# A change to a kernel

A Trainium2 kernel in raw Bass. Each change is traced through the code before it is run; then its result is given, and at the end why.

## The inputs

From the reference program:

~~~python
D_MODEL = 2048
BATCH = 1
SEQ = 256
DEPTH = 1
DEC_BATCH = 8
DEC_SEQ = 8
PAST_LEN = 256
PAGE_SIZE = 128
HEAD_DIM = 128
NSA_HEADS = 8
NSA_KV_HEADS = 2
NSA_GROUP = NSA_HEADS // NSA_KV_HEADS
CMP_LEN = 32
CMP_STRIDE = 16
SEL_BLOCK = 64
SEL_TOP_N = 16
WINDOW = 512
FORCE_BONUS = 1.0e4
MOBA_HEADS = 4
MOBA_BLOCK = 256
MOBA_TOP_K = 3
MEM_HEADS = 4
N_MEM = 256
NSA_Q_BLOCK = 64
MOBA_Q_BLOCK = 32
NSA_WIDTH = NSA_HEADS * HEAD_DIM
NSA_KV_WIDTH = NSA_KV_HEADS * HEAD_DIM
MOBA_WIDTH = MOBA_HEADS * HEAD_DIM
MEM_WIDTH = MEM_HEADS * HEAD_DIM
N_BRANCH = 3
IN_SPLITS = (NSA_WIDTH, 2 * NSA_KV_WIDTH, 2 * NSA_KV_WIDTH, 2 * NSA_KV_WIDTH, 3 * NSA_HEADS, NSA_WIDTH,
             MOBA_WIDTH, 2 * MOBA_WIDTH, MOBA_WIDTH, MEM_WIDTH, MEM_WIDTH, N_BRANCH * D_MODEL)
IN_WIDTH = sum(IN_SPLITS)
RMS_EPS = 1e-6
NEG_INF = -1e30
kernel_name = 'hybrid_nsa_moba_memory_step'
_drawn_inputs = setup_inputs
def setup_inputs(seed: int = 0) -> dict:
    key = jax.random.key(seed)
    ks = jax.random.split(key, 24)
    f32 = jnp.float32
    n_pages = PAST_LEN // PAGE_SIZE
    n_pool = (5 * DEC_BATCH * n_pages + 3) // 4
    win_rows = min(WINDOW, PAST_LEN)
    def nrm(k, shape, scale):
        return jax.random.normal(k, shape, f32) * scale
    page_table = jax.random.permutation(ks[0], n_pool)[:DEC_BATCH * n_pages].reshape(DEC_BATCH, n_pages).astype(jnp.int32)
    return {
        'x_prompt': nrm(ks[1], (BATCH, SEQ, D_MODEL), 1.0),
        'x_sample': nrm(ks[2], (DEC_BATCH, DEC_SEQ, D_MODEL), 1.0),
        'cache_cmp_kv': nrm(ks[3], (DEPTH, n_pool, PAGE_SIZE, 2, NSA_KV_HEADS, HEAD_DIM), 1.0),
        'cache_sel_kv': nrm(ks[4], (DEPTH, n_pool, PAGE_SIZE, 2, NSA_KV_HEADS, HEAD_DIM), 1.0),
        'cache_moba_kv': nrm(ks[5], (DEPTH, n_pool, PAGE_SIZE, 2, MOBA_HEADS, HEAD_DIM), 1.0),
        'cache_win_kv': nrm(ks[6], (DEPTH, DEC_BATCH, win_rows, 2, NSA_KV_HEADS, HEAD_DIM), 1.0),
        'cache_mem_kv': nrm(ks[7], (DEPTH, DEC_BATCH, N_MEM, 2, MEM_HEADS, HEAD_DIM), 1.0),
        'page_table': page_table,
        'mem_prompt': nrm(ks[8], (BATCH, N_MEM, D_MODEL), 1.0),
        'norm_g': 1.0 + nrm(ks[9], (DEPTH, D_MODEL), 0.1),
        'w_in': nrm(ks[10], (DEPTH, D_MODEL, IN_WIDTH), D_MODEL ** -0.5),
        'phi_pos': nrm(ks[11], (DEPTH, 2, CMP_LEN, HEAD_DIM), 0.1),
        'phi_w1': nrm(ks[12], (DEPTH, 2, CMP_LEN, HEAD_DIM, HEAD_DIM), (CMP_LEN * HEAD_DIM) ** -0.5),
        'phi_w2': nrm(ks[13], (DEPTH, 2, HEAD_DIM, HEAD_DIM), HEAD_DIM ** -0.5),
        'mem_norm_g': 1.0 + nrm(ks[14], (DEPTH, D_MODEL), 0.1),
        'w_mem_kv': nrm(ks[15], (DEPTH, D_MODEL, 2 * MEM_WIDTH), D_MODEL ** -0.5),
        'w_br_nsa': nrm(ks[16], (DEPTH, NSA_WIDTH, D_MODEL), NSA_WIDTH ** -0.5),
        'w_br_moba': nrm(ks[17], (DEPTH, MOBA_WIDTH, D_MODEL), MOBA_WIDTH ** -0.5),
        'w_br_mem': nrm(ks[18], (DEPTH, MEM_WIDTH, D_MODEL), MEM_WIDTH ** -0.5),
        'w_out': nrm(ks[19], (DEPTH, D_MODEL, D_MODEL), D_MODEL ** -0.5),
        'final_norm_g': 1.0 + nrm(ks[20], (D_MODEL,), 0.1),
    }
def setup_inputs(seed=0):
    import zlib
    import numpy as np
    out = dict(_drawn_inputs(seed))
    spreads = {}
    factors = {'phi_pos': 5.805}
    for name, (base, spread) in spreads.items():
        noise = np.random.default_rng([zlib.crc32(name.encode()), seed]).standard_normal(out[name].shape)
        drawn = base * np.exp(spread * noise) if base else spread * noise
        out[name] = jnp.asarray(drawn.astype(out[name].dtype))
    for name, factor in factors.items():
        out[name] = (out[name] * factor).astype(out[name].dtype)
    return out
~~~

## The kernel

This version passes the check below. Parts that the changes do not touch are left out, as marked.

~~~python
import numpy as np
import concourse.bass as bass
from concourse import mybir
from contextlib import ExitStack
P = 128
D_MODEL, SEQ, DEC_BATCH, DEC_SEQ, PAST, PAGE = 2048, 256, 8, 8, 256, 128
HD, NSA_H, GROUPS, MOBA_H, MEM_H, N_MEM = 128, 8, 2, 4, 4, 256
REP = NSA_H // GROUPS
CMP_LEN, CMP_STRIDE = 32, 16
N_CMP = SEQ // CMP_STRIDE - 1
EPS = 1e-6
NEG = -1e30
KB = D_MODEL // P
N_SMP = DEC_BATCH * DEC_SEQ
TOK = SEQ + N_SMP
HEADS = NSA_H + MOBA_H + MEM_H
PAGES = PAST // PAGE
KEYS_S = PAST + DEC_SEQ
SEQS = DEC_BATCH + 1
SCALE = HD ** -0.5
W_CMP, W_SEL, W_WIN, W_GN = 1024, 1536, 2048, 2560
W_ZN, W_QB, W_KB, W_ZB, W_QM, W_ZM, W_GM = 2584, 3608, 4120, 5144, 5656, 6168, 6680
# ... lines 23 to 28 stand in the diff
ALU = mybir.AluOpType
ACT = mybir.ActivationFunctionType
AX = mybir.AxisListType.X
class Chain:
    def __init__(self, eng, sem):
        self.eng, self.sem, self.n, self.reg, self.per, self.at = eng, sem, 0, None, 0, 0
    def loop(self, reg, per):
        self.reg, self.per, self.at = reg, per, 0
# ... lines 37 to 39 left out
        self.reg, self.at = None, 0
    def add(self, ins):
        self.at += 1
        ins.then_inc(self.sem, 1)
        return self.n + self.at if self.reg is None else self.reg * self.per + (self.n + self.at)
    def wait(self, mark):
        self.eng.wait_ge(self.sem, mark)
    def link(self, ins):
        self.wait(self.add(ins))
    def settle(self):
        self.n, self.at = self.n + self.at, 0
def build(nc, A):
    ctx = ExitStack()
    with ctx:
        def sem(name):
            return ctx.enter_context(nc.semaphore(name))
        BASE = 16512
        LIMIT = 229344
        ctx.enter_context(nc.sbuf_tensor("arena", [P, (LIMIT - BASE) // 4 - 64], f32))
        top = [BASE]
        def at(name, shape, dt, offset):
            size = 4 * int(np.prod(shape[1:]))
            assert offset % 32 == 0 and offset + size <= LIMIT - 64, (name, offset, size)
            return nc.alloc_sbuf_tensor_at(name, shape, dt, offset=offset)
        def fixed(name, shape, dt=f32):
            t = at(name, shape, dt, top[0])
            top[0] += -(-4 * int(np.prod(shape[1:])) // 32) * 32
            return t
        raw = fixed("raw", [P, 2, KB, P])
        w_hi = fixed("w_hi", [P, 2, KB, P], f32r)
        w_lo = fixed("w_lo", [P, 2, KB, P], f32r)
        h_hi = fixed("h_hi", [P, KB, TOK], f32r)
        h_lo = fixed("h_lo", [P, KB, TOK], f32r)
        ident = fixed("ident", [P, P])
        ones = fixed("ones", [P, P])
        gains = fixed("gains", [P, 3, KB])
# ... lines 76 to 85 left out
        st = fixed("st", [P, 16])
# ... lines 87 to 94 left out
        F = top[0]
        Z_, O_, Q_, K_, V_, G_ = F, F + 20480, F + 40960, F + 61440, F + 81920, F + 94208
        x_t = at("x_t", [P, KB, TOK], f32, Z_)
# ... lines 98 to 111 left out
        inv_m = at("inv_m", [P, N_MEM], f32, G_ + 7168)
        w_gn = at("w_gn", [P, KB, NGP], f32, G_ + 8192)
        fold = at("fold", [P, NGP], f32, G_ + 10240)
        hx = at("hx", [P, 2, 288], f32, G_ + 7168)
        he = at("he", [P, 2, 288], f32, G_ + 9472)
        z_t = at("z_t", [P, HEADS, TOK], f32, Z_)
        o_t = at("o_t", [P, HEADS, TOK], f32, O_)
# ... lines 119 to 126 stand in the diff
        p_x = fixed("p_x", [P, 2, SEQ])
        assert top[0] <= K_ + 4 * 4 * TOK
        top[0] = G_ + 4608
        pt_ab = fixed("pt_ab", [P, 2, 512])
        pt_x = fixed("pt_x", [P, 2, SEQ])
        vc_g = fixed("vc_g", [P, P])
        z_tmp = fixed("z_tmp", [P, TOK])
        p_c = at("p_c", [P, 2, P], f32, Z_ + 15 * 4 * TOK)
        top[0] = K_
# ... lines 136 to 143 left out
        top[0] = V_
# ... lines 145 to 149 left out
        top[0] = G_
# ... lines 151 to 156 left out
        top[0] = G_ + 4608
        vs_new = fixed("vs_new", [P, 8 * P])
        ptb = [fixed(f"ptb{n}", [P, 3, P]) for n in range(2)]
        top[0] = used_up
        oz = fixed("oz", [P, 2, TOK])
        g12 = fixed("g12", [P, 2, 2, TOK])
        assert top[0] <= F
# ... lines 164 to 175 stand in the diff
        vnew_dram = nc.dram_tensor("vnew_scratch", [N_SMP, 8 * P], f32, kind="Internal").ap()
        def two(name):
            return [sem(f"{name}{u}") for u in range(2)]
        raw_ready, hi_ready, lo_ready, mm_done, w_free = [two(n) for n in ("raw_ready", "hi_ready", "lo_ready", "mm_done", "w_free")]
        v_out, g12_rdy = two("v_out"), two("g12_rdy")
        m_in, x_in, raw0_in, raw1_in = [[sem(f"{name}{n}") for n in range(4)] for name in ("m_in", "x_in", "raw0_in", "raw1_in")]
        v_raw_in = [sem(f"v_raw_in{n}") for n in range(4)]
        v_hi_rdy, v_lo_rdy = sem("v_hi_rdy"), sem("v_lo_rdy")
        (gains_in, ones_rdy, wg0_rdy, hi1_rdy, lo1_rdy, x_squared, m_squared, x_summed, m_summed, ss_done, rms_v, rms_r, hi_x, lo_x, hi_m, lo_m, gn_in, gn_rdy, gn_done, gn_copied,
         consts_in, g_turned, g_tanh, g_rows, pages_in, cmp_in, pos_in, own_cmp, hid_x, hid_e, hid_rdy, kc_done,
         kc_rdy, v_turned, v_rows_rdy, kv_out, gate_wr, gate_rd, vnew_wr, win_wr) = [sem(n) for n in (
             "gains_in ones_rdy wg0_rdy hi1_rdy lo1_rdy x_squared m_squared x_summed m_summed ss_done rms_v rms_r hi_x lo_x hi_m lo_m gn_in gn_rdy gn_done gn_copied "
             "consts_in g_turned g_tanh g_rows pages_in cmp_in pos_in own_cmp hid_x hid_e hid_rdy kc_done "
             "kc_rdy v_turned v_rows_rdy kv_out gate_wr gate_rd vnew_wr win_wr").split()]
        (s_ready, vc_rdy, max_rdy, exp_done, p_ready, pt_ready, pt_copied, o_ready, o_copied, z_rdy, z_tanh, z_done, g0_rdy,
         smp_saved, pt_win_copied) = [sem(n) for n in ("s_ready vc_rdy max_rdy exp_done p_ready pt_ready pt_copied o_ready "
                                        "o_copied z_rdy z_tanh z_done g0_rdy smp_saved pt_win_copied").split()]
        (b_staged, kt_in, vs_in, bs_ready, bvc_rdy, bmax_rdy, bexp_done, bp_ready, bpt_ready, bpt_copied, brow_ready,
# ... lines 194 to 205 stand in the diff
            flat = p_x[:].rearrange("p q n -> p (q n)")
            if i >= MOBA_H:
                return p_x[:, q, :]
            return flat[:, P:3 * P] if q else flat[:, 0:P]
        @block.sync
        def _(sp):
            def weight_tile(u, j):
                sp.wait_ge(lo_ready[u], j + 1)
# ... lines 214 to 220 left out
            def memory_rows(n):
                sp.dma_start(m_t[:, 4 * n:4 * n + 4, :], A["m_t"][:, 4 * n:4 * n + 4, :]).then_inc(m_in[n], 16)
            def page_of(b, n):
                return sp.value_load(pages[0:1, b * PAGES + n:b * PAGES + n + 1], min_val=0, max_val=A["n_pool"] - 1)
            def compression_page(b, n):
                page = page_of(b, n)
                for c in range(2):
                    sp.dma_start(cmp_t[:, c, 2 * b:2 * b + 2, n * PAGE:(n + 1) * PAGE],
                                 A["cmp_pages"][bass.ds(page, 1), c, :, :, :].rearrange("a p g r -> p (a g) r")).then_inc(cmp_in, 16)
            for u in range(2):
                sp.sem_inc(raw_ready[u], 16)
            sp.dma_start(gains[:], A["gains"]).then_inc(gains_in, 16)
            for n in range(4):
                sp.dma_start(raw[:, 0, 4 * n:4 * n + 4, :].rearrange("p k c -> p (k c)"),
                             A["stream"][0, :, 4 * n * P:(4 * n + 4) * P]).then_inc(raw0_in[n], 16)
# ... lines 236 to 268 left out
            def load_values(b):
                for n in range(PAGES):
                    page = page_of(b, n)
                    sp.dma_start(vs_sel[:, n, :], A["sel_v"][bass.ds(page, 1)].rearrange("a p c -> p (a c)")).then_inc(vs_in, 16)
                    sp.dma_start(vs_moba[:, n, :], A["moba_v"][bass.ds(page, 1)].rearrange("a p c -> p (a c)")).then_inc(vs_in, 16)
                sp.dma_start(vs_win[:], A["win_v"][b].rearrange("n p c -> p n c")).then_inc(vs_in, 16)
                sp.dma_start(vs_mem[:], A["mem_v"][b].rearrange("n p c -> p n c")).then_inc(vs_in, 16)
                sp.dma_start(vs_new[0:DEC_SEQ, :], vnew_dram[b * DEC_SEQ:(b + 1) * DEC_SEQ, :]).then_inc(vs_in, 16)
            for i in range(NSA_H):
                weight_tile(1, J_Z + i + 1)
                if i == NSA_H - 1:
                    sp.wait_ge(o_ready, NSA_H)
                    sp.wait_ge(vnew_wr, 16)
                    sp.wait_ge(new_zero, 1)
                    load_values(0)
                weight_tile(0, J_Z + i + 2)
                if i == NSA_H - 2:
                    sp.wait_ge(s_ready, 3 * NSA_H)
                    sp.wait_ge(kv_out, 32)
                    sp.wait_ge(smp_saved, 2)
                    load_keys(0)
                if i == NSA_H - 1:
                    sp.wait_ge(bs_ready, 3)
                    load_keys(1)
            for b in range(DEC_BATCH):
                weight_tile(1, J_G0 + b + 1)
                if b + 1 < DEC_BATCH:
                    sp.wait_ge(brow_ready, b + 1)
                    load_values(b + 1)
                weight_tile(0, J_G0 + b + 2)
                if b + 2 < DEC_BATCH:
                    sp.wait_ge(bs_ready, 3 * (b + 2))
# ... lines 301 to 311 stand in the diff
                pool.sem_inc(v_out[u], 16)
            pool.dma_start(w_gn[:], A["w_gn"]).then_inc(gn_in, 16)
            pool.dma_start(fold[:], A["fold"]).then_inc(gn_in, 16)
            pool.wait_ge(mm_done[1], 4)
            pool.dma_start(pages[:], A["page_table"]).then_inc(pages_in, 16)
            for dst, name in ((w_phi2, "phi_w2"), (dist, "dist"), (mask_cmp, "mask_cmp"),
                              (vis_cmp, "vis_cmp"), (slopes, "slopes"), (ident, "ident")):
                pool.dma_start(dst[:], A[name]).then_inc(consts_in, 16)
# ... lines 320 to 332 left out
            for u in range(2):
                pool.wait_ge(mm_done[u], J_MEM + 5)
            pool.dma_start(cmp_t[:, :, 2 * SEQS, :], A["phi_pos"]).then_inc(pos_in, 16)
            for u in range(2):
                pool.wait_ge(w_free[u], J_CMP + 2 + 1)
            pool.dma_start(A["mem_out"][0:4].rearrange("t p c -> p t c"), kv_t[:, 12:16, 0:N_MEM]).then_inc(kv_out, 16)
            pool.dma_start(A["kv_out"][0:12].rearrange("t p c -> p t c"), kv_t[:, 0:12, :]).then_inc(kv_out, 16)
            for u in range(2):
                pool.wait_ge(w_free[u], J_V + 1)
            nc.gpsimd.tensor_copy(q_smp[:].rearrange("p b h t -> p h b t"), q_t[:, :, SEQ:TOK].rearrange("p h (b t) -> p h b t", t=DEC_SEQ)).then_inc(smp_saved, 1)
            nc.gpsimd.tensor_copy(k_smp[:], kv_t[:, 4:12, SEQ:TOK]).then_inc(smp_saved, 1)
# ... lines 344 to 346 left out
            for dst, name in ((bias_nsa, "bias_nsa"), (bias_moba, "bias_moba")):
                pool.dma_start(dst[:], A[name]).then_inc(bias_in, 16)
# ... lines 349 to 351 left out
            for b in range(DEC_BATCH):
# ... lines 353 to 355 left out
                nc.gpsimd.tensor_copy(kt_nsa[:, :, PAST:KEYS_S], k_smp[:, 0:4, cols]).then_inc(b_staged, 1)
                nc.gpsimd.tensor_copy(kt_moba[:, :, PAST:KEYS_S], k_smp[:, 4:8, cols]).then_inc(b_staged, 1)
                nc.gpsimd.tensor_copy(qb_pad[:, :, 0:DEC_SEQ], q_smp[:, b, NSA_H:HEADS, :]).then_inc(b_staged, 1)
                if b == 0:
                    pool.wait_ge(o_ready, NSA_H)
                    nc.gpsimd.memset(vs_new[:], 0.0).then_inc(new_zero, 1)
            for n in range(DEC_BATCH):
                pool.wait_ge(mm_done[1], J_MRG + 2 * n + 2)
# ... lines 364 to 382 stand in the diff
                pool.wait_ge(v_out[u], 16 * 7)
        @block.scalar
        def _(act):
            def split_hi(u, j):
                act.wait_ge(raw_ready[u], j * 16 + 16)
                act.wait_ge(mm_done[u], j + 1)
                nc.scalar.activation(w_hi[:, u], raw[:, u], ACT.Copy).then_inc(hi_ready[u], 1)
            act.sem_inc(v_rows_rdy, 2)
            for n in range(4):
                act.dma_start(x_t[:, 4 * n:4 * n + 2, :], A["x_t"][:, 4 * n:4 * n + 2, :]).then_inc(x_in[n], 16)
            for n in range(4):
                act.dma_start(raw[:, 1, 4 * n:4 * n + 4, :].rearrange("p k c -> p (k c)"),
                              A["stream"][1, :, 4 * n * P:(4 * n + 4) * P]).then_inc(raw1_in[n], 16)
            def high_part(hi, x, gain, n, done):
                for kb in range(4 * n, 4 * n + 4):
                    nc.scalar.activation(hi[:, kb, :], x[:, kb, :], ACT.Identity, scale=gains[:, gain, kb:kb + 1]).then_inc(done, 1)
            def square(sq, x, n, done):
                nc.scalar.activation(sq[:, 4 * n:4 * n + 4], x[:, 4 * n:4 * n + 4], ACT.Square).then_inc(done, 1)
# ... lines 401 to 406 left out
            for n in range(4):
                act.wait_ge(raw1_in[n], 16)
                nc.scalar.activation(w_hi[:, 1, 4 * n:4 * n + 4], raw[:, 1, 4 * n:4 * n + 4], ACT.Copy).then_inc(hi1_rdy, 1)
# ... lines 410 to 496 left out
            def sample_exps(b):
                act.wait_ge(bmax_rdy, b * 3 + 1)
                nc.scalar.activation(pb_nsa[:, 0:KEYS_S], pb_nsa[:, 0:KEYS_S], ACT.Exp, bias=nmx[:, 0:1], accum_out=sums[:, 0:1]).then_inc(bexp_done, 1)
                nc.scalar.activation(pb_nsa[0:64, 288:288 + N_CMP], S0[0:64, 272:272 + N_CMP], ACT.Exp, bias=nmx[0:64, 1:2],
                                     accum_out=sums[0:64, 1:2]).then_inc(bexp_done, 1)
# ... lines 502 to 527 left out
            def gate0_tile(u, b):
                split_hi(u, b + (J_G0 + 1))
                act.wait_ge(w_free[u], b + (J_G0 + 2))
                nc.scalar.activation(g0_t[:, b * 2 + u, :], g0_t[:, b * 2 + u, :], ACT.Tanh, scale=0.5).then_inc(g0_rdy, 1)
            for b in range(DEC_BATCH):
# ... lines 533 to 536 left out
                nc.scalar.activation(o_win[:], OB[:, 64:P], ACT.Copy).then_inc(bo_copied, 1)
                nc.scalar.activation(o_t[:, NSA_H:HEADS, SEQ + b * DEC_SEQ:SEQ + (b + 1) * DEC_SEQ],
                                     OB[:, P:3 * P].rearrange("p (h t) -> p h t", t=32)[:, :, 0:DEC_SEQ], ACT.Copy).then_inc(bo_copied, 1)
                gate0_tile(1, b)
            def oz_high(h0, h1):
                for h in range(h0, h1):
                    act.wait_ge(oz_rdy, h + 1)
                    nc.scalar.activation(oz_hi[:, h, :], oz[:, h % 2, :], ACT.Copy).then_inc(oz_hi_rdy, 1)
            oz_high(0, 4)
            for k in range(KB // 2):
                for br in range(2):
                    for u in range(2):
                        split_hi(u, k * 3 + (J_MRG + br + 1))
                        act.wait_ge(w_free[u], k * 3 + (J_MRG + br + 2))
                        nc.scalar.activation(g12[:, u, br, :], g12[:, u, br, :], ACT.Tanh, scale=0.5).then_inc(g12_rdy[u], 1)
                        if k == 0 and br * 2 + u < 3:
                            oz_high(4 + 4 * (br * 2 + u), 8 + 4 * (br * 2 + u))
                for u in range(2):
# ... lines 555 to 565 stand in the diff
            def split_lo(u, j):
                dve.wait_ge(hi_ready[u], j + 1)
                nc.vector.tensor_tensor(w_lo[:, u], raw[:, u], w_hi[:, u].bitcast(f32), ALU.subtract).then_inc(lo_ready[u], 1)
            for u in range(2):
                dve.sem_inc(lo_ready[u], 1)
                dve.sem_inc(w_free[u], 1)
            dve.sem_inc(hi_ready[0], 1)
            dve.sem_inc(lo_ready[0], 1)
            dve.sem_inc(mrg_lo_rdy, 1)
            nc.vector.memset(ones[:], 1.0).then_inc(ones_rdy, 1)
            def root_input(n, total, v_sem):
                nc.vector.tensor_scalar(rt[:, 0, 0:n], total, 1.0 / D_MODEL, EPS, ALU.mult, ALU.add).then_inc(v_sem, 1)
            def inverse_root(n, out, r_sem, count):
                v, t, y = rt[:, 0, 0:n], rt[:, 1, 0:n], out[:, 0:n]
                dve.wait_ge(r_sem, count)
# ... lines 581 to 585 left out
            def low_part(lo, x, hi, gain, n, ready, done):
                for kb in range(4 * n, 4 * n + 4):
                    dve.wait_ge(ready, kb + 1)
                    nc.vector.scalar_tensor_tensor(lo[:, kb, :], x[:, kb, :], gains[:, gain, kb:kb + 1], hi[:, kb, :].bitcast(f32),
                                                   ALU.mult, ALU.subtract).then_inc(done, 1)
            def key_tile(n, bk, j):
                dve.wait_ge(mm_done[n % 2], j + 2)
                nc.vector.tensor_tensor(kv_t[:, 4 + n, :], bk[:, 0:TOK], inv[:], ALU.mult).then_inc(w_free[n % 2], 1)
# ... lines 594 to 677 left out
            for k in range(2):
                for u in range(2):
# ... lines 680 to 682 left out
                    rows = kv_t[:, 2 * k + u, 0:SEQ].rearrange("p (g n s) -> p g s n", g=PAGES, s=CMP_STRIDE)
# ... lines 684 to 697 left out
            def hidden_in(c):
                bk = (S0, S1)[c]
# ... lines 700 to 817 left out
            def z_gated(u, i):
                slot = z_t[:, i * 2 + u, :]
# ... lines 820 to 864 left out
            def oz_split(h0, h1):
                for h in range(h0, h1, 2):
                    for u in range(2):
                        if h:
                            dve.wait_ge(oz_lo_rdy, h + u - 1)
                        nc.vector.scalar_tensor_tensor(oz[:, u, :], o_t[:, h + u, :], 0.5, z_t[:, h + u, :], ALU.mult,
                                                       ALU.mult).then_inc(oz_rdy, 1)
                    for u in range(2):
                        dve.wait_ge(oz_hi_rdy, h + u + 1)
                        nc.vector.tensor_tensor(oz_lo[:, h + u, :], oz[:, u, :], oz_hi[:, h + u, :].bitcast(f32),
                                                ALU.subtract).then_inc(oz_lo_rdy, 1)
            dve.wait_ge(o_copied, NSA_H)
            dve.wait_ge(bo_copied, 3 * DEC_BATCH)
            oz_split(0, 4)
            for k in range(KB // 2):
                for br in range(2):
                    for u in range(2):
                        dve.wait_ge(mm_done[u], k * 3 + (J_MRG + br + 2))
                        nc.vector.tensor_tensor(g12[:, u, br, :], W[u][:, 0:TOK], inv[:], ALU.mult).then_inc(w_free[u], 1)
# ... lines 884 to 886 left out
                for u in range(2):
                    banks = ((S0, S1, S2), (P0, P1, OB))[u]
                    dve.wait_ge(mm_done[u], k * 3 + (J_MRG + 4))
                    dve.wait_ge(g0_rdy, KB)
                    dve.wait_ge(g12_rdy[u], k * 2 + 2)
                    dve.wait_ge(mrg_lo_rdy, k * 2 + (u + 1))
                    nc.vector.scalar_tensor_tensor(bt[:, 0, :], g0_t[:, k * 2 + u, :], 1.0, banks[0][:, 0:TOK], ALU.add, ALU.mult)
                    ch.link(nc.vector.scalar_tensor_tensor(bt[:, 1, :], g12[:, u, 0, :], 1.0, banks[1][:, 0:TOK], ALU.add, ALU.mult))
                    nc.vector.scalar_tensor_tensor(bt[:, 2, :], g12[:, u, 1, :], 1.0, banks[2][:, 0:TOK], ALU.add,
                                                   ALU.mult).then_inc(w_free[u], 1)
                    ch.link(nc.vector.tensor_tensor(bt[:, 0, :], bt[:, 0, :], bt[:, 1, :], ALU.add))
                    dve.wait_ge(w_free[u], k * 3 + (J_MRG + 4))
# ... lines 899 to 939 stand in the diff
                pe.sem_inc(mm_done[u], 1)
            def part(u, j, hi, lo, n, kbs, out=None, first=0, last=KB - 1, spare=False):
                if kbs[0] == 0:
                    pe.wait_ge(lo_ready[u], j + 2)
                    if not spare:
                        pe.wait_ge(w_free[u], j + 1)
                out = W[u] if out is None else out
                for kb in kbs:
                    nc.tensor.matmul(out[:, 0:n], w_hi[:, u, kb, :], hi[:, kb, :], start=(kb == first), stop=False)
                    nc.tensor.matmul(out[:, 0:n], w_hi[:, u, kb, :], lo[:, kb, :], start=False, stop=False)
                    mm = nc.tensor.matmul(out[:, 0:n], w_lo[:, u, kb, :], hi[:, kb, :], start=False, stop=(kb == last))
                if kbs[-1] == KB - 1:
                    mm.then_inc(mm_done[u], 1)
            ALL, PART_A, PART_B, PART_C = range(KB), range(0, 5), range(5, 10), range(10, KB)
# ... lines 954 to 961 left out
            for kb in range(KB):
                if kb % 4 == 0:
                    pe.wait_ge(x_in[kb // 4], 32)
                    pe.wait_ge(wg0_rdy, kb // 4 + 1)
                mm = nc.tensor.matmul(W[0][:, 0:TOK], raw[:, 0, kb, :], x_t[:, kb, :], start=(kb == 0), stop=(kb == KB - 1))
            mm.then_inc(mm_done[0], 1)
# ... lines 968 to 1053 left out
            def prompt_scores(i):
# ... lines 1055 to 1057 left out
                c0 = N_CMP + P
# ... lines 1059 to 1067 left out
                c1 = P if i < MOBA_H else SEQ
# ... lines 1069 to 1073 left out
            def prompt_turn(i):
# ... lines 1075 to 1087 left out
                else:
                    for kb in range(2):
                        for q in range(2):
                            c0 = P * (kb ^ (1 - q))
# ... lines 1092 to 1115 left out
            def sample_scores(b):
# ... lines 1117 to 1129 left out
                for g in range(GROUPS):
                    h0 = (b * 2 + g) * N_CMP
# ... lines 1132 to 1206 left out
            for k in range(KB // 2):
# ... lines 1208 to 1210 left out
                for u in range(2):
                    banks = ((S0, S1, S2), (P0, P1, OB))[u]
                    j = k * 3 + (J_MRG + 2)
                    for bk, h0, h1 in ((banks[0], 0, 8), (banks[1], 8, 12), (banks[2], 12, 16)):
                        if k == 0 and u == 0:
                            for h in range(h0, h1, 2):
                                pe.wait_ge(oz_lo_rdy, h + 2)
# ... lines 1218 to 1243 stand in the diff
    a = {k: np.asarray(v) for k, v in inputs.items()}
    n_pool = a["cache_sel_kv"].shape[1]
    def tiles(m, c0, n):
        return m[:, c0:c0 + n * P].reshape(KB, P, n, P).transpose(2, 1, 0, 3).reshape(n, P, KB * P)
    w_in = a["w_in"][0]
    w_br = np.concatenate([a["w_br_nsa"][0], a["w_br_moba"][0], a["w_br_mem"][0]], 0)
    sel, win, mob = tiles(w_in, W_SEL, 4), tiles(w_in, W_WIN, 4), tiles(w_in, W_KB, 8)
    g = tiles(w_in, W_GM, 48)
    br = tiles(w_br, 0, KB)
    merge = [x for k in range(KB // 2) for x in (g[16 + 2 * k:18 + 2 * k], g[32 + 2 * k:34 + 2 * k], br[2 * k:2 * k + 2])]
    w_q = np.concatenate([tiles(w_in, 0, 8), tiles(w_in, W_QB, 4), tiles(w_in, W_QM, 4)], 0)
    phi = a["phi_w1"][0].reshape(2, 2, CMP_STRIDE, HD, HD).transpose(0, 1, 3, 2, 4).reshape(4, P, KB * P)
# ... lines 1256 to 1262 stand in the diff
    def keys_t(x):
        return x.transpose(0, 3, 2, 1)
    q, s = np.arange(SEQ)[:, None], np.arange(SEQ)[None, :]
    dist = np.where(s <= q, s - q, NEG).astype(np.float32)
    dist = np.concatenate([dist[:P, P:], dist[:P, :P], dist[P:]], 1)
    ends = np.arange(N_CMP) * CMP_STRIDE + CMP_LEN - 1
    seen = ends[None, :] <= np.arange(SEQ)[:, None]
# ... lines 1270 to 1283 left out
    w_gn = np.zeros((P, KB, NGP), np.float32)
    w_gn[:, :, :NG] = w_in[:, W_GN:W_GN + NG].reshape(KB, P, NG).transpose(1, 0, 2)
    pos = np.zeros((P, 2, PAST), np.float32)
    pos[:, :, :CMP_LEN] = a["phi_pos"][0].transpose(2, 0, 1)
    host = {
        "w_gn": w_gn, "fold": np.tile(np.eye(NGP, dtype=np.float32), (P // NGP, 1)),
        "stream": stream,
# ... lines 1291 to 1296 stand in the diff
        "cmp_pages": cmp_c.transpose(0, 2, 4, 3, 1).reshape(n_pool, 2, HD, GROUPS, PAGE // CMP_STRIDE, CMP_STRIDE
                                                            ).swapaxes(4, 5).reshape(n_pool, 2, HD, GROUPS, PAGE),
        "sel_k": keys_t(sel_c[:, :, 0]), "sel_v": sel_c[:, :, 1].reshape(n_pool, PAGE, -1),
        "moba_k": keys_t(moba_c[:, :, 0]), "moba_v": moba_c[:, :, 1].reshape(n_pool, PAGE, -1),
        "win_k": keys_t(win_c[:, :, 0]), "win_v": win_c[:, :, 1].reshape(DEC_BATCH, 2, P, -1),
        "mem_k": keys_t(mem_c[:, :, 0]), "mem_v": mem_c[:, :, 1].reshape(DEC_BATCH, 2, P, -1),
        "cache_win": win_c.reshape(DEC_BATCH, PAST, -1),
# ... lines 1304 to 1310 stand in the diff
        arrays["in_" + name] = np.ascontiguousarray(v)
        A[name] = nc.dram_tensor("in_" + name, v.shape, mybir.dt.from_np(v.dtype), kind="ExternalInput").ap()
    for name, shape in out_shapes.items():
# ... lines 1314 to 1320 stand in the diff
        both = np.stack([kv[:, ks], kv[:, vs]], 1)
        return both[:SEQ][None, None], both[SEQ:].reshape(1, DEC_BATCH, DEC_SEQ, 2, -1, HD)
    cmp_p, cmp_s = pick([0, 1], [2, 3])
    sel_p, sel_s = pick([4, 5], [12, 13])
    win_p, win_s = pick([6, 7], [14, 15])
    mob_p, mob_s = pick([8, 9, 10, 11], [16, 17, 18, 19])
    win_all = np.concatenate([res["out_win_old"].reshape(1, DEC_BATCH, PAST, 2, GROUPS, HD), win_s], 2)
# ... lines 1328 to 1330 left out
    return tuple(np.ascontiguousarray(v) for v in out)
~~~

## The check

Each version is built for the chip and then run in the instruction-level simulator with its race detector on. The run must end, and the outputs must be finite and agree with the reference within bounds. A version can fail by a data race, a semaphore race, a deadlock, NaN or inf, wrong values, a read of memory that it has not written, or a refusal by the build. The simulator fills memory that was never written with NaN and refuses most reads of bytes that still belong to an earlier tile.

## Change 1, to the kernel above

~~~diff
--- before.py
+++ after.py
@@ -23,6 +23,7 @@
 NG = 3 * NSA_H
 J_K, J_MEM, J_CMP, J_Q, J_PHI, J_V, J_Z, J_G0, J_MRG, J_OUT, J_END = 0, 4, 8, 10, 16, 20, 24, 32, 40, 64, 72
 NGP = 32
+OC = 512
 f32 = mybir.dt.float32
 f32r = mybir.dt.float32r
 i32 = mybir.dt.int32
@@ -119,8 +120,8 @@
         g0_t = at("g0_t", [P, KB, TOK], f32, Q_)
         oz_hi = at("oz_hi", [P, HEADS, TOK], f32r, Z_)
         oz_lo = at("oz_lo", [P, HEADS, TOK], f32r, O_)
-        mrg_hi = at("mrg_hi", [P, KB, TOK], f32r, K_)
-        mrg_lo = at("mrg_lo", [P, KB, TOK], f32r, K_ + 20480)
+        mrg = at("mrg", [P, KB, 2 * TOK], f32r, K_)
+        mrg_hi = mrg[:, :, 0:TOK]
         top[0] = K_
         p_sel = fixed("p_sel", [P, 384])
         p_win = fixed("p_win", [P, 384])
@@ -164,12 +165,13 @@
         top[0] = K_ + 40960
         bt = fixed("bt", [P, 3, TOK])
         top[0] = Z_
-        y_t = fixed("y_t", [P, KB, TOK])
-        y_out = fixed("y_out", [P, KB, TOK])
-        y_sq = fixed("y_sq", [P, 2, TOK])
-        y_ss = fixed("y_ss", [P, TOK])
-        y_last = fixed("y_last", [P, TOK])
-        y_diag = fixed("y_diag", [P, 3, P])
+        y_t = fixed("y_t", [P, 3, D_MODEL])
+        y_out = fixed("y_out", [P, 3, D_MODEL])
+        y_gain = fixed("y_gain", [P, D_MODEL])
+        y_sq = fixed("y_sq", [P, OC])
+        y_ss = fixed("y_ss", [P, 4, 3])
+        y_v3, y_m, y_f, y_tmp = [fixed(name, [P, 3]) for name in ("y_v3", "y_m", "y_f", "y_tmp")]
+        assert top[0] <= K_
         bank = [ctx.enter_context(nc.psum_tensor(f"bank{n}", [P, 512], f32)) for n in range(8)]
         W, (S0, S1, S2, P0, P1, OB) = bank[:2], bank[2:]
         gate_dram = nc.dram_tensor("gate_scratch", [N_SMP, NG], f32, kind="Internal").ap()
@@ -194,12 +196,15 @@
          brow_copied, bo_ready, bo_copied, pad_zero, new_zero, pc_zero, pb_zero, bias_in) = [
             sem(n) for n in ("b_staged kt_in vs_in bs_ready bvc_rdy bmax_rdy bexp_done bp_ready bpt_ready bpt_copied "
                              "brow_ready brow_copied bo_ready bo_copied pad_zero new_zero pc_zero pb_zero bias_in").split()]
-        (oz_rdy, oz_hi_rdy, oz_lo_rdy, mrg_rdy, mrg_hi_rdy, mrg_lo_rdy, y_in, y_sums, y_squared, y_ssd, y_v, y_r, y_turned, y_inv, y_rdy, y_wr) = [
-            sem(n) for n in ("oz_rdy oz_hi_rdy oz_lo_rdy mrg_rdy mrg_hi_rdy mrg_lo_rdy y_in y_sums y_squared y_ssd y_v y_r "
-                             "y_turned y_inv y_rdy y_wr").split()]
+        (oz_rdy, oz_hi_rdy, oz_lo_rdy, mrg_rdy, mrg_hi_rdy, mrg_lo_rdy, y_in, y_done, y_put, y_zero, y_squared, y_v, y_r, y_fac, y_gained, y_rdy, y_rdy_act, y_wr) = [
+            sem(n) for n in ("oz_rdy oz_hi_rdy oz_lo_rdy mrg_rdy mrg_hi_rdy mrg_lo_rdy y_in y_done y_put y_zero y_squared y_v y_r "
+                             "y_fac y_gained y_rdy y_rdy_act y_wr").split()]
         dve_chain = sem("dve_chain")
         carrier = sem("carrier")
         block = ctx.enter_context(nc.Block())
+        out_sets = ((W[0], W[1], S0), (S2, P0, P1))
+        rows_of = (N_SMP, P, P)
+        halves = (slice(0, N_SMP), slice(N_SMP, P))
         def one(t, idx, n=TOK, first=0):
             return t[:, bass.ds(idx, 1), first:first + n].rearrange("p a c -> p (a c)")
         def cross_rows(i, q):
@@ -301,11 +306,20 @@
                     load_keys(b + 2)
             weight_tile(1, J_MRG + 1)
             weight_tiles(J_MRG + 2, J_END)
-            for n in range(8):
-                sp.wait_ge(y_rdy, 2 * (n + 1))
-                sp.dma_start(A["y_out"][2 * n:2 * n + 2].rearrange("t p c -> p t c"),
-                             y_out[:, 2 * n:2 * n + 2, :]).then_inc(y_wr, 16)
-            sp.wait_ge(y_wr, 128)
+            half = D_MODEL // 2
+            sp.wait_ge(y_rdy, 1)
+            sp.dma_start(A["y_out"][0:P, 0:half], y_out[:, 1, 0:half]).then_inc(y_wr, 16)
+            sp.wait_ge(y_rdy_act, 1)
+            sp.dma_start(A["y_out"][SEQ:TOK], y_out[0:N_SMP, 0, :]).then_inc(y_wr, 16)
+            sp.wait_ge(y_rdy, 2)
+            sp.dma_start(A["y_out"][0:P, half:], y_out[:, 1, half:]).then_inc(y_wr, 16)
+            sp.wait_ge(y_rdy_act, 2)
+            sp.dma_start(A["y_out"][P:SEQ, 0:half], y_out[:, 2, 0:half]).then_inc(y_wr, 16)
+            for n in range(2):
+                sp.wait_ge(y_rdy, 3 + n)
+                sp.dma_start(A["y_out"][P:SEQ, half + n * OC:half + (n + 1) * OC],
+                             y_out[:, 2, half + n * OC:half + (n + 1) * OC]).then_inc(y_wr, 16)
+            sp.wait_ge(y_wr, 6 * 16)
         @block.gpsimd
         def _(pool):
             for u in range(2):
@@ -364,19 +378,11 @@
                 pool.dma_start(A["win_old"][n], A["cache_win"][n]).then_inc(win_wr, 16)
             for u in range(2):
                 pool.wait_ge(mm_done[u], J_OUT + 1)
-            pool.dma_start(y_t[:], A["x_t"]).then_inc(y_in, 16)
+            pool.dma_start(y_t[:, 1:3, :], A["x_rows"][0:SEQ].rearrange("(n p) c -> p n c", p=P)).then_inc(y_in, 16)
+            pool.dma_start(y_t[0:N_SMP, 0, :], A["x_rows"][SEQ:TOK]).then_inc(y_in, 16)
             pool.wait_ge(mrg_rdy, KB)
-            nc.gpsimd.memset(y_ss[:], 0.0).then_inc(y_sums, 1)
-            with pool.Fori(0, KB // 2 - 1) as k:
-                for u in range(2):
-                    pool.wait_ge(w_free[u], k + (J_OUT + 2))
-                    nc.gpsimd.tensor_tensor(y_sq[:, u, :], one(y_t, k * 2 + u), one(y_t, k * 2 + u), ALU.mult).then_inc(y_sums, 1)
-                    pool.wait_ge(y_sums, k * 4 + (2 * u + 2))
-                    nc.gpsimd.tensor_tensor(y_ss[:], y_ss[:], y_sq[:, u, :], ALU.add).then_inc(y_sums, 1)
-            pool.wait_ge(w_free[0], J_END + 1)
-            nc.gpsimd.tensor_tensor(y_sq[:, 0, :], y_t[:, KB - 2, :], y_t[:, KB - 2, :], ALU.mult).then_inc(y_sums, 1)
-            pool.wait_ge(y_sums, 2 * KB - 2)
-            nc.gpsimd.tensor_tensor(y_ss[:], y_ss[:], y_sq[:, 0, :], ALU.add).then_inc(y_sums, 1)
+            pool.dma_start(y_gain[:], A["gain_rows"]).then_inc(y_in, 16)
+            nc.gpsimd.memset(y_ss[:], 0.0).then_inc(y_zero, 1)
             pool.wait_ge(win_wr, 16 * DEC_BATCH)
             pool.wait_ge(kv_out, 32)
             for u in range(2):
@@ -555,11 +561,31 @@
                     split_hi(u, k * 3 + (J_MRG + 3))
                     act.wait_ge(mrg_rdy, k * 2 + u + 1)
                     nc.scalar.activation(mrg_hi[:, k * 2 + u, :], bt[:, 0, :], ACT.Copy).then_inc(mrg_hi_rdy, 1)
-            with act.Fori(0, KB // 2 - 1) as k:
-                for u in range(2):
-                    split_hi(u, k + (J_OUT + 1))
-            act.wait_ge(y_v, 1)
-            nc.scalar.activation(st[:, 3:6], st[:, 0:3], ACT.Sqrt).then_inc(y_r, 1)
+            def squared(g, n):
+                r = slice(0, rows_of[n])
+                act.wait_ge(y_put, 3 * g + n + 1)
+                act.wait_ge(y_squared, 3 * g + n)
+                nc.scalar.activation(y_sq[r, :], y_t[r, n, g * OC:(g + 1) * OC], ACT.Square,
+                                     accum_out=y_ss[r, g, n:n + 1]).then_inc(y_squared, 1)
+            def root(n0, n1, count):
+                act.wait_ge(y_v, count)
+                nc.scalar.activation(y_f[:, n0:n1], y_m[:, n0:n1], ACT.Sqrt).then_inc(y_r, 1)
+            def scaled(n, rows, c0, c1, count):
+                act.wait_ge(y_fac, count)
+                nc.scalar.activation(y_out[0:rows, n, c0:c1], y_out[0:rows, n, c0:c1], ACT.Copy, scale=y_f[0:rows, n:n + 1]).then_inc(y_rdy_act, 1)
+            act.wait_ge(y_zero, 1)
+            for t in range(2, KB):
+                split_hi(t % 2, J_OUT + t // 2)
+                if t >= 5 and t % 4 == 1:
+                    for n in range(3):
+                        squared(t // 4 - 1, n)
+            squared(3, 0)
+            squared(3, 1)
+            root(0, 2, 1)
+            act.wait_ge(y_gained, 11)
+            scaled(0, N_SMP, 0, D_MODEL, 1)
+            root(2, 3, 2)
+            scaled(2, P, 0, D_MODEL // 2, 2)
         @block.vector
         def _(dve):
             ch = Chain(dve, dve_chain)
@@ -899,41 +925,76 @@
                     nc.vector.tensor_tensor(bt[:, 0, :], bt[:, 0, :], bt[:, 2, :], ALU.add).then_inc(mrg_rdy, 1)
                     split_lo(u, k * 3 + (J_MRG + 3))
                     dve.wait_ge(mrg_hi_rdy, k * 2 + (u + 1))
-                    nc.vector.tensor_tensor(mrg_lo[:, k * 2 + u, :], bt[:, 0, :], mrg_hi[:, k * 2 + u, :].bitcast(f32),
+                    nc.vector.tensor_tensor(mrg[:, k * 2 + u, TOK:TOK + N_SMP], bt[:, 0, SEQ:TOK],
+                                            mrg[:, k * 2 + u, SEQ:TOK].bitcast(f32), ALU.subtract)
+                    nc.vector.tensor_tensor(mrg[:, k * 2 + u, TOK + N_SMP:], bt[:, 0, 0:SEQ], mrg[:, k * 2 + u, 0:SEQ].bitcast(f32),
                                             ALU.subtract).then_inc(mrg_lo_rdy, 1)
-            def out_block(u, k):
-                dve.wait_ge(mm_done[u], k + (J_OUT + 2))
-                nc.vector.scalar_tensor_tensor(one(y_t, k * 2 + u), W[u][:, 0:TOK], 0.5, one(y_t, k * 2 + u), ALU.mult,
-                                               ALU.add).then_inc(w_free[u], 1)
-            split_lo(0, J_OUT + 1)
-            dve.wait_ge(y_in, 16)
-            out_block(0, 0)
-            out_block(1, 0)
-            split_lo(1, J_OUT + 1)
-            with dve.Fori(1, KB // 2 - 1) as k:
-                for u in range(2):
-                    out_block(u, k)
-                    split_lo(u, k + (J_OUT + 1))
-            for u in range(2):
-                dve.wait_ge(mm_done[u], J_END + 1)
-                nc.vector.scalar_tensor_tensor(y_t[:, KB - 2 + u, :], W[u][:, 0:TOK], 0.5, y_t[:, KB - 2 + u, :], ALU.mult,
-                                               ALU.add).then_inc(w_free[u], 1)
-            dve.wait_ge(w_free[1], J_END + 1)
-            nc.vector.tensor_tensor(y_last[:], y_t[:, KB - 1, :], y_t[:, KB - 1, :], ALU.mult).then_inc(y_squared, 1)
-            v, y, t = st[:, 0:3], st[:, 3:6], st[:, 6:9]
-            dve.wait_ge(y_ssd, 1)
-            nc.vector.tensor_scalar(v, S0[:, 0:3], 1.0 / D_MODEL, EPS, ALU.mult, ALU.add).then_inc(y_v, 1)
+            def out_sample(g):
+                bk = out_sets[g % 2][0]
+                slot = y_t[0:N_SMP, 0, g * OC:(g + 1) * OC]
+                dve.wait_ge(y_done, 2 * g + 1)
+                ch.link(nc.vector.scalar_tensor_tensor(slot, bk[halves[0], :], 0.5, slot, ALU.mult, ALU.add))
+                nc.vector.scalar_tensor_tensor(slot, bk[halves[1], :], 0.5, slot, ALU.mult, ALU.add).then_inc(y_put, 1)
+            def out_prompt(g, n):
+                slot = y_t[:, n, g * OC:(g + 1) * OC]
+                if n == 1:
+                    dve.wait_ge(y_done, 2 * g + 2)
+                else:
+                    dve.wait_ge(mm_done[1], J_OUT + 2 * g + 3)
+                nc.vector.scalar_tensor_tensor(slot, out_sets[g % 2][n][:], 0.5, slot, ALU.mult, ALU.add).then_inc(y_put, 1)
+            def gained_rows(g, n):
+                r, c = slice(0, rows_of[n]), slice(g * OC, (g + 1) * OC)
+                dve.wait_ge(y_put, 3 * g + n + 1)
+                nc.vector.tensor_tensor(y_out[r, n, c], y_t[r, n, c], y_gain[r, c], ALU.mult).then_inc(y_gained, 1)
+            def mean(n0, n1):
+                nc.vector.scalar_tensor_tensor(y_m[:, n0:n1], y_ss[:, 3, n0:n1], 1.0 / D_MODEL, y_v3[:, n0:n1], ALU.mult, ALU.add).then_inc(y_v, 1)
+            def newton(n0, n1):
+                v, y, t = y_m[:, n0:n1], y_f[:, n0:n1], y_tmp[:, n0:n1]
+                ch.link(nc.vector.reciprocal(y, y))
+                ch.link(nc.vector.scalar_tensor_tensor(t, y, -0.5, y, ALU.mult, ALU.mult))
+                ch.link(nc.vector.tensor_tensor(t, t, v, ALU.mult))
+                nc.vector.scalar_tensor_tensor(y, t, 1.5, y, ALU.add, ALU.mult).then_inc(y_fac, 1)
+            def scaled(n, c0, c1):
+                nc.vector.tensor_scalar_mul(y_out[:, n, c0:c1], y_out[:, n, c0:c1], y_f[:, n:n + 1]).then_inc(y_rdy, 1)
+            for t in range(2, KB):
+                if t >= 5 and t % 4 == 1:
+                    g = t // 4 - 1
+                    if g == 0:
+                        dve.wait_ge(y_in, 48)
+                    out_sample(g)
+                    out_prompt(g, 1)
+                    out_prompt(g, 2)
+                split_lo(t % 2, J_OUT + t // 2)
+                if t >= 5 and t % 4 == 1:
+                    for n in range(3):
+                        gained_rows(g, n)
+            dve.wait_ge(y_squared, 9)
+            ch.link(nc.vector.tensor_tensor(y_v3[:], y_ss[:, 0, :], y_ss[:, 1, :], ALU.add))
+            ch.link(nc.vector.tensor_tensor(y_v3[:], y_v3[:], y_ss[:, 2, :], ALU.add))
+            ch.link(nc.vector.tensor_scalar(y_v3[:], y_v3[:], 1.0 / D_MODEL, EPS, ALU.mult, ALU.add))
+            out_sample(3)
+            gained_rows(3, 0)
+            out_prompt(3, 1)
+            gained_rows(3, 1)
+            dve.wait_ge(y_squared, 11)
+            mean(0, 2)
             dve.wait_ge(y_r, 1)
-            ch.link(nc.vector.reciprocal(y, y))
-            ch.link(nc.vector.scalar_tensor_tensor(t, y, -0.5, y, ALU.mult, ALU.mult))
-            ch.link(nc.vector.tensor_tensor(t, t, v, ALU.mult))
-            ch.link(nc.vector.scalar_tensor_tensor(y, t, 1.5, y, ALU.add, ALU.mult))
-            for n in range(3):
-                nc.vector.tensor_scalar_mul(y_diag[:, n, :], ident[:], st[:, 3 + n:4 + n]).then_inc(y_turned, 1)
-            dve.wait_ge(y_inv, 1)
-            for kb in range(KB):
-                nc.vector.scalar_tensor_tensor(y_out[:, kb, :], y_t[:, kb, :], gains[:, 2, kb:kb + 1], S1[:, 0:TOK],
-                                               ALU.mult, ALU.mult).then_inc(y_rdy, 1)
+            newton(0, 2)
+            dve.wait_ge(y_fac, 1)
+            dve.wait_ge(y_gained, 11)
+            scaled(1, 0, D_MODEL // 2)
+            out_prompt(3, 2)
+            last = slice(3 * OC, D_MODEL)
+            dve.wait_ge(y_put, 12)
+            ch.link(nc.vector.tensor_tensor_reduce(out=y_out[:, 2, last], in0=y_t[:, 2, last], in1=y_t[:, 2, last], scale=1.0, scalar=0.0,
+                                                   op0=ALU.mult, op1=ALU.add, accum_out=y_ss[:, 3, 2:3]))
+            mean(2, 3)
+            scaled(1, D_MODEL // 2, D_MODEL)
+            dve.wait_ge(y_r, 2)
+            newton(2, 3)
+            dve.wait_ge(y_fac, 2)
+            scaled(2, D_MODEL // 2, 3 * OC)
+            nc.vector.scalar_tensor_tensor(y_out[:, 2, last], y_t[:, 2, last], y_f[:, 2:3], y_gain[:, last], ALU.mult, ALU.mult).then_inc(y_rdy, 1)
         @block.tensor
         def _(pe):
             for u in range(2):
@@ -1218,26 +1279,38 @@
                                 part(u, j, oz_hi, oz_lo, TOK, range(h, h + 2), bk, h0, h1 - 1)
                         else:
                             part(u, j, oz_hi, oz_lo, TOK, range(h0, h1), bk, h0, h1 - 1)
-            pe.wait_ge(mrg_lo_rdy, KB)
-            part(0, J_OUT, mrg_hi, mrg_lo, TOK, range(0, KB - 1))
-            pe.wait_ge(mrg_lo_rdy, KB + 1)
-            part(0, J_OUT, mrg_hi, mrg_lo, TOK, range(KB - 1, KB))
-            part(1, J_OUT, mrg_hi, mrg_lo, TOK, ALL)
-            with pe.Fori(1, KB // 2) as k:
-                for u in range(2):
-                    part(u, k + J_OUT, mrg_hi, mrg_lo, TOK, ALL)
-            firsts = (0, P, TOK - P)
-            pe.wait_ge(y_sums, 2 * KB - 1)
-            for n, first in enumerate(firsts):
-                nc.tensor.matmul(S0[:, n:n + 1], y_ss[:, first:first + P], ones[:, 0:1], start=(n == 0), stop=False, skip_group_check=True)
-            pe.wait_ge(y_squared, 1)
-            for n, first in enumerate(firsts):
-                mm = nc.tensor.matmul(S0[:, n:n + 1], y_last[:, first:first + P], ones[:, 0:1], start=False, stop=True, skip_group_check=True)
-            mm.then_inc(y_ssd, 1)
-            for n, (c0, c1) in enumerate(((0, P), (P, SEQ), (SEQ, TOK))):
-                pe.wait_ge(y_turned, n + 1)
-                mm = nc.tensor.matmul(S1[:, c0:c1], ones[:], y_diag[:, n, P - (c1 - c0):P], start=True, stop=True)
-            mm.then_inc(y_inv, 1)
+            def out_tile(t):
+                u, g, q = t % 2, t // 4, t % 4
+                sample, *prompt = out_sets[g % 2]
+                pe.wait_ge(lo_ready[u], J_OUT + t // 2 + 2)
+                if t == 0:
+                    pe.wait_ge(w_free[0], J_OUT + 1)
+                    pe.wait_ge(w_free[1], J_OUT)
+                if t == 4:
+                    pe.wait_ge(w_free[1], J_OUT + 1)
+                if g >= 2 and q == 0:
+                    pe.wait_ge(y_put, 3 * (g - 1))
+                if g == 0:
+                    pe.wait_ge(mrg_lo_rdy, 4 * q + 5)
+                high, low = [[w[:, u, 4 * i:4 * i + 4, :].rearrange("p k c -> p (k c)") for i in range(4)] for w in (w_hi, w_lo)]
+                for i in range(4):
+                    kb = 4 * q + i
+                    both = mrg[:, kb, SEQ:TOK + N_SMP]
+                    nc.tensor.matmul(sample[:], both, high[i], start=(kb == 0), stop=False)
+                    mm = nc.tensor.matmul(sample[:], both, low[i], start=False, stop=(kb == KB - 1))
+                if q == 3:
+                    mm.then_inc(y_done, 1)
+                for n in range(2):
+                    for i in range(4):
+                        kb, h0, l0 = 4 * q + i, n * P, TOK + N_SMP + n * P
+                        nc.tensor.matmul(prompt[n][:], mrg[:, kb, h0:h0 + P], high[i], start=(kb == 0), stop=False)
+                        nc.tensor.matmul(prompt[n][:], mrg[:, kb, l0:l0 + P], high[i], start=False, stop=False)
+                        mm = nc.tensor.matmul(prompt[n][:], mrg[:, kb, h0:h0 + P], low[i], start=False, stop=(kb == KB - 1))
+                    if n == 0 and q == 3:
+                        mm.then_inc(y_done, 1)
+                mm.then_inc(mm_done[u], 1)
+            for t in range(KB):
+                out_tile(t)
 def kernel(**inputs):
     import concourse.bacc as bacc
     from concourse.bass_utils import run_bass_kernel_spmd
@@ -1256,7 +1329,8 @@
     stream = np.concatenate([
         sel[:2], win[:2], mob[:4], tiles(a["w_mem_kv"][0], 0, 8), tiles(w_in, W_CMP, 4), w_q[:12],
         np.stack([w_q[12:], phi], 1).reshape(8, P, KB * P), sel[2:], win[2:], mob[4:],
-        tiles(w_in, W_ZN, 8), tiles(w_in, W_ZB, 4), tiles(w_in, W_ZM, 4), g[:16], *merge, tiles(a["w_out"][0], 0, KB)], 0)
+        tiles(w_in, W_ZN, 8), tiles(w_in, W_ZB, 4), tiles(w_in, W_ZM, 4), g[:16], *merge,
+        a["w_out"][0].reshape(4, 4, P, 4, OC).transpose(3, 0, 2, 1, 4).reshape(KB, P, KB * P)], 0)
     assert stream.shape[0] == 2 * J_END
     def blocks_t(x):
         return x.reshape(-1, KB, P).transpose(2, 1, 0)
@@ -1291,6 +1365,7 @@
         "x_t": blocks_t(x),
         "m_t": blocks_t(a["mem_prompt"].reshape(N_MEM, D_MODEL)),
         "gains": np.stack([a["norm_g"][0], a["mem_norm_g"][0], a["final_norm_g"]]).reshape(3, KB, P).transpose(2, 0, 1),
+        "x_rows": x, "gain_rows": np.tile(a["final_norm_g"][None, :], (P, 1)),
         "page_table": a["page_table"].reshape(1, -1),
         "phi_w2": a["phi_w2"][0].transpose(1, 0, 2),
         "phi_pos": pos.reshape(P, 2, PAGES, PAGE // CMP_STRIDE, CMP_STRIDE).swapaxes(3, 4).reshape(P, 2, PAST),
@@ -1304,7 +1379,7 @@
         "dist": dist, "mask_cmp": mask_cmp, "vis_cmp": vis, "slopes": slopes,
         "bias_nsa": bias_nsa, "bias_moba": bias_moba.reshape(P, KEYS_S), "ident": np.eye(P, dtype=np.float32),
     }
-    out_shapes = {"y_out": (KB, P, TOK), "kv_out": (20, P, TOK), "mem_out": (8, P, N_MEM), "win_old": (DEC_BATCH, PAST, 4 * HD)}
+    out_shapes = {"y_out": (TOK, D_MODEL), "kv_out": (20, P, TOK), "mem_out": (8, P, N_MEM), "win_old": (DEC_BATCH, PAST, 4 * HD)}
     nc = bacc.Bacc("TRN2", target_bir_lowering=False, num_devices=1)
     A, arrays = {"n_pool": n_pool}, {}
     for name, v in host.items():
@@ -1314,7 +1389,7 @@
         A[name] = nc.dram_tensor("out_" + name, shape, f32, kind="ExternalOutput").ap()
     build(nc, A)
     res = run_bass_kernel_spmd(nc, [arrays], core_ids=[0]).results[0]
-    y = res["out_y_out"].reshape(D_MODEL, TOK).T
+    y = res["out_y_out"]
     kv = res["out_kv_out"].transpose(2, 0, 1)
     mem = res["out_mem_out"].transpose(2, 0, 1)
     def pick(ks, vs):
~~~

### Trace

1. The hunks in order.
- `OC = 512` is new.
- `mrg_hi`/`mrg_lo` become one buffer `mrg [P, KB, 2*TOK]` at `K_`, with `mrg_hi` a view.
- The `y_*` buffers at `Z_` become row-major, with `y_gain`, `y_ss`, `y_v3`, `y_m`, `y_f` and `y_tmp`.
- Semaphores change: `y_done`, `y_put`, `y_zero`, `y_fac`, `y_gained` and `y_rdy_act` in; `y_sums`, `y_ssd`, `y_turned` and `y_inv` out.
- `out_sets` names banks (W0, W1, S0) and (S2, P0, P1).
- Sync stores six pieces. Pool loads `x_rows` and `gain_rows` and clears `y_ss`.
- Scalar squares, takes roots and scales. Vector evacuates, multiplies by gain, runs Newton and scales.
- TensorE swaps operands: `mrg` is stationary, weights are moving.
- The host reorders `w_out`, adds two inputs and changes the output shape.

2. Space. `y_t` is 24576 bytes and `y_out` ends at 49152. `y_gain` ends at 57344, `y_sq` at 59392, `y_ss` at 59456 (48 padded to 64), and four times 32 gives 59584. `K_` is 61440 above `Z_`, so the assert holds. `mrg` is 16·640·4 = 40960, ending exactly where `bt` starts.

3. Weight layout. `reshape(4, 4, P, 4, OC).transpose(3, 0, 2, 1, 4)` gives (g, q, p, i, c), so tile t = 4g+q holds at i*512+c the weight of row q*512+i*128+p and column g*512+c. The kernel takes `4 * i:4 * i + 4` of 128 each, 512 moving columns, with `kb = 4 * q + i`. The stream index is 128+t, hence u = t%2 and j = 64+t//2. The contraction agrees, and 512 fp32 outputs fill one bank.

4. `mrg` columns. High parts are 0:320, the sample's low part 320:384, the prompt's low part 384:640. `both` is 256:384, 64 high and 64 low columns, so output rows 0:64 hold high·W and 64:128 hold low·W. `l0` is 384 + n·128, the right block. Adding the halves in `out_sample` gives the sample product, and both terms carry 0.5. The second read starts at PSUM partition 64 while its SBUF input starts at 0. The Trainium skill's VectorE page limits differing starts only between SBUF inputs, and one operand here is PSUM, so it is legal.

5. Are both low writes seen by TensorE, since only the second increments `mrg_lo_rdy`? Both are VectorE instructions in order. The skill's PSUM page calls that queue strict FIFO. The first read of `mrg` is behind `mrg_lo_rdy >= 4*q + 5`: one initial plus kb 0..3 is 5, and q=3 needs 17, the final count.

6. Banks. Are they free at t=0? Group j leaves `w_free` at j+2. `w_free[0] >= 65` means merge group 63 on u=0 has been read from S0, S1, S2. `w_free[1] >= 64` means gate group 62 left W1. Meanwhile VectorE may read P0, P1, OB, which are other banks. At t=4, set 1 needs P0 and P1: `w_free[1] >= 65` closes that. At t=8, `y_put >= 3` is group 0 evacuated; at t=12, `y_put >= 6` is group 1.

7. Evacuation counts. For g=0 the sample bank waits `y_done >= 1`, prompt 1 waits 2, and prompt 2 waits `mm_done[1] >= 67`, which is tile 3 (j=65, value 67). For g=3 it is 73, tile 15. TensorE works in a different bank while each is read.

8. Weight buffers. At t=2 `split_hi(0, 65)` waits `mm_done[0] >= 66`, tile 0 finished. `split_lo` raises `lo_ready[0]` to 67, and `out_tile(2)` waits 64+1+2 = 67. At t=15 j=71, and `out_tile(15)` waits 73. Tiles 0 and 1 were split in the merge with j = 21+43 = 64.

9. Does a cycle arise? At t=5 VectorE needs tile 3 before splitting tile 5; tiles 3 and 4 need no tile-5 data. Scalar then waits for `y_put` 1..3, given before VectorE waits on `hi_ready` for t=6. At t=13 VectorE needs tile 11, whose bank gate was `y_put >= 3`; tile 12 needs 6, given at t=9. Scalar's early `y_zero` needs `mrg_rdy >= 16`, which VectorE raises with Scalar's merge work already in program order before this wait. None closes on itself.

10. Overlays. `y_t` lies over `oz_hi` and the first 4096 bytes of `oz_lo`; the loads wait for `mm_done` 65 on both sides, after the last reads of oz. `y_out` covers the rest of `oz_lo` and part of `g0_t`; it is first written after `y_in >= 48`, behind the same waits. `y_gain`, `y_ss` and `y_sq` lie over `g0_t`; Pool's load and memset follow `mrg_rdy >= 16`, and Scalar's first `y_sq` follows `y_zero`. VectorE's statistics buffers are behind its own `g0_t` reads. `mrg` occupies the same total range as before; its writes follow `bo_copied >= 24`, directly or through `mrg_rdy`. Declarations of some older tenants are left out.

11. `y_in` takes three loads, and the only wait is the total 48, so partial increments cannot mislead it.

12. Statistics. `squared(g, n)` waits its own count 3g+n, protecting `y_sq`. VectorE waits 9 and sums g=0..2 through links, then waits 11 for (3,0) and (3,1). Rows 64:128 of n=0 stay zero from the memset, so `y_m` is EPS there and finite. The prompt-2 last block is summed by `tensor_tensor_reduce` with a link before `mean(2, 3)`. Its scratch output lands in `y_out[:, 2, 1536:]`, rewritten by the last instruction. That builder's signature is not printed here, a small risk.

13. Newton. `root` gives sqrt(v), `reciprocal` inverts it, t = -0.5·y·y·v, and y·(t+1.5) is right. `y_r` and `y_fac` order each column pair. In `mean`, `y_v3` already carries EPS and the division by 2048, so the last term adds correctly.

14. Final scaling. `y_gained` reaches 9+2 = 11, which both engines await. Scalar scales n=0 and n=2 columns 0:1024; VectorE scales n=1, then n=2 columns 1024:1536, and writes 1536:2048 fresh. Nothing overlaps. `ACT.Copy` with a pointer scale: the ScalarE page allows per-partition scale, though the Trainium skill does not say of a builder restriction for Copy.

15. Stores. `y_rdy` 1, 2, 3, 4 match n=1 left, n=1 right, n=2 1024:1536, n=2 1536:2048. `y_rdy_act` 1, 2 match the sample rows and n=2 left. Six DMAs give 96, as waited.

16. Removed `w_free` increments in the output phase had waiters in Pool's loop, the old `part` calls and VectorE's `y_last` step; all are gone. The remaining `y` on the host is [320, 2048], the shape the transpose gave.

17. Weighing. No ordering, layout or count fault appears. The riskiest new access is TensorE's reuse of merge banks for set 0 and set 1, closed by `pe.wait_ge(w_free[1], J_OUT + 1)` at t=4 and the two waits at t=0. Residual risk is in the builder's acceptance of the reduce and of Copy with a pointer scale. The forecast is a pass.

Verdict before the run: it passes the check (chance of passing: 86 in 100).

### Result

The version passed the check.

## Why change 1 passed

A near version failed with a data race:

~~~text
RaceCondition: Single-core race (core 0)
WRITE(y_ss_135) without proper synchronization with prior op READ(g0_t_97) which is DVE instruction #834, but this WRITE is only synchronized with DVE instructions through #833.
Prior Instruction I-4172 : DVE TensorScalarPtr wait:S[mrg_lo_rdy]>=15 out=[dt.float32@bt_130_set:[[960, 128], [1, 320]]] in=[dt.float32@g0_t_97_set+4480:[[5120, 128], [1, 320]], 1, dt.float32@bank2_set:[[512, 128], [1, 320]]] op0=AluOpType.add reverse0=False op1=AluOpType.mult reverse1=False apply_transpose=False is_tensor_scalar_addr=False is_scalar_tensor_tensor=True is_tensor_tensor_scan=False negate_second_output=False 
[cut]
~~~

From that version to this one:

~~~diff
--- before.py
+++ after.py
@@ -381,4 +381,5 @@
             pool.dma_start(y_t[:, 1:3, :], A["x_rows"][0:SEQ].rearrange("(n p) c -> p n c", p=P)).then_inc(y_in, 16)
             pool.dma_start(y_t[0:N_SMP, 0, :], A["x_rows"][SEQ:TOK]).then_inc(y_in, 16)
+            pool.wait_ge(mrg_rdy, KB)
             pool.dma_start(y_gain[:], A["gain_rows"]).then_inc(y_in, 16)
             nc.gpsimd.memset(y_ss[:], 0.0).then_inc(y_zero, 1)
@@ -564,4 +565,5 @@
                 r = slice(0, rows_of[n])
                 act.wait_ge(y_put, 3 * g + n + 1)
+                act.wait_ge(y_squared, 3 * g + n)
                 nc.scalar.activation(y_sq[r, :], y_t[r, n, g * OC:(g + 1) * OC], ACT.Square,
                                      accum_out=y_ss[r, g, n:n + 1]).then_inc(y_squared, 1)
~~~

The tightest place is the reuse of `g0_t`. With `Q_` at `Z_` + 40960, `y_ss` starts at `Z_` + 59392, byte 18432 of `g0_t`. That is inside slot 14 (17920 to 19200). VectorE reads slot 14 at k=7, u=0, after both TensorE groups may already be finished. Pool's `mm_done[u] >= J_OUT + 1` only shows that TensorE finished group 63, so it does not cover that read. `pool.wait_ge(mrg_rdy, KB)` does: count 15 comes later on VectorE in that same u=0 pass and count 16 comes at the same point of the u=1 pass. Pool's memset of `y_ss` therefore follows the read.

The near version lacked this wait before the memset. Its message names that pair: WRITE `y_ss` against READ `g0_t` at +4480 = 14·320, by I-4172, which waits `mrg_lo_rdy` >= 15 = 7·2+1. Its write was ordered only through DVE #833.

`y_gain` covers bytes 8192 to 16384 of `g0_t`, slots 6 to 12. TensorE's group-63 `w_free` waits likely order those reads already.

The added `y_squared` wait orders successive uses of `y_sq`; the visible message shows nothing about it. The rule comes from the code's offsets and the message.

The trace in hindsight. Step 10 decided it: it placed `y_ss` over `g0_t` and closed the memset with `mrg_rdy >= 16`, the wait that the near version lacked. Step 12 closed the second differing line. Step 17 ranked TensorE's bank reuse as riskiest, while the near run broke at the overlay of step 10. Step 5 rests on VectorE queue order; the VectorE page warns that the pipeline flush is no visibility fence, and the pass settles nothing there for the chip. The pass settles the builder doubts of steps 12 and 14: `tensor_tensor_reduce` and `ACT.Copy` with a pointer scale were accepted. Step 10 left older tenants of the range unseen in omitted lines.

To carry over. When a new buffer is laid over an old one, compute which slot of the old tenant it covers and require the new write to be ordered after the last read of that slot, directly or through another engine's waits; TensorE's completion count does not cover a VectorE read that comes after it.
